# A change to a kernel

A Trainium2 kernel in raw Bass for eight cores. Each change is traced through the code before it is run; then its result is given, and at the end why.

## The inputs

From the reference program:

~~~python
D_MODEL = 2048
BATCH = 4
SEQ = 2048
DEPTH = 1
DEC_BATCH = 128
DEC_SEQ = 8
PAST_LEN = 16384
PAGE_SIZE = 128
MIX_WIDTH = D_MODEL
GLA_WIDTH = MIX_WIDTH // 2
GMLP_WIDTH = MIX_WIDTH - GLA_WIDTH
GLA_HEADS = 4
GLA_DV = GLA_WIDTH // GLA_HEADS
GLA_DK = GLA_DV // 2
GLA_KEY_WIDTH = GLA_HEADS * GLA_DK
GLA_GATE_RANK = 16
GLA_TAU = 16.0
GLA_CHUNK = 64
GMLP_GROUPS = 8
GMLP_GROUP_DIM = GMLP_WIDTH // GMLP_GROUPS
GMLP_CHUNK = 128
D_FF = -(-8 * D_MODEL // (3 * 256)) * 256
PLE_DIM = 256
EPS = 1e-6
IN_SIZES = (GLA_KEY_WIDTH, GLA_KEY_WIDTH, GLA_WIDTH, GLA_WIDTH, GLA_GATE_RANK, GMLP_WIDTH, GMLP_WIDTH)
IN_WIDTH = sum(IN_SIZES)
kernel_name = 'hybrid_gla_gmlp_step'
def setup_inputs(seed: int = 0) -> dict:
    key = jax.random.key(seed)
    ks = jax.random.split(key, 26)
    def nrm(k, shape, scale):
        return jax.random.normal(k, shape, jnp.float32) * scale
    def gain(k, shape):
        return 1.0 + nrm(k, shape, 0.02)
    return {
        'x_prompt': nrm(ks[0], (BATCH, SEQ, D_MODEL), 1.0),
        'x_sample': nrm(ks[1], (DEC_BATCH, DEC_SEQ, D_MODEL), 1.0),
        'state_gla': nrm(ks[2], (DEPTH, DEC_BATCH, GLA_HEADS, GLA_DK, GLA_DV), 0.3),
        'p_prompt': nrm(ks[3], (DEPTH, BATCH, SEQ, PLE_DIM), 1.0),
        'p_sample': nrm(ks[4], (DEPTH, DEC_BATCH, DEC_SEQ, PLE_DIM), 1.0),
        'g_mix': gain(ks[5], (DEPTH, D_MODEL)),
        'w_in': nrm(ks[6], (DEPTH, D_MODEL, IN_WIDTH), D_MODEL ** -0.5),
        'w_a2': nrm(ks[7], (DEPTH, GLA_GATE_RANK, GLA_KEY_WIDTH), GLA_GATE_RANK ** -0.5),
        'b_a': nrm(ks[8], (DEPTH, GLA_KEY_WIDTH), 0.1),
        'g_gla_norm': gain(ks[9], (DEPTH, GLA_HEADS, GLA_DV)),
        'g_gmlp_ln': gain(ks[10], (DEPTH, GMLP_WIDTH)),
        'b_gmlp_ln': nrm(ks[11], (DEPTH, GMLP_WIDTH), 0.02),
        'w_s': nrm(ks[12], (DEPTH, GMLP_GROUPS, GMLP_CHUNK, GMLP_CHUNK), 0.5 * GMLP_CHUNK ** -0.5),
        'b_s': 1.0 + nrm(ks[13], (DEPTH, GMLP_GROUPS, GMLP_CHUNK), 0.1),
        'g_gmlp_out': gain(ks[14], (DEPTH, GMLP_WIDTH)),
        'w_out': nrm(ks[15], (DEPTH, MIX_WIDTH, D_MODEL), MIX_WIDTH ** -0.5),
        'g_ffn': gain(ks[16], (DEPTH, D_MODEL)),
        'w_ffn_in': nrm(ks[17], (DEPTH, D_MODEL, 2 * D_FF), D_MODEL ** -0.5),
        'w_ffn_out': nrm(ks[18], (DEPTH, D_FF, D_MODEL), D_FF ** -0.5),
        'w_ple': nrm(ks[19], (DEPTH, PLE_DIM, D_MODEL), PLE_DIM ** -0.5),
        'g_ple': gain(ks[20], (DEPTH, D_MODEL)),
        'g_ple_gate': gain(ks[21], (DEPTH, D_MODEL)),
        'w_ple_gate': nrm(ks[22], (DEPTH, D_MODEL, D_MODEL), D_MODEL ** -0.5),
        'g_final': gain(ks[23], (D_MODEL,)),
    }
~~~

## The kernel

This version passes the check below. Parts that the changes do not touch are left out, as marked.

~~~python
import numpy as np
import concourse.bass as bass
import concourse.mybir as mybir
from concourse.bass_utils import run_bass_kernel_spmd
from contextlib import ExitStack
import types
F32 = mybir.dt.float32
BF16 = mybir.dt.bfloat16
AF = mybir.ActivationFunctionType
ALU = mybir.AluOpType
AX = mybir.AxisListType
D = 2048
NPT = 8
NT = 9
NTOK = NT * 128
# ... lines 16 to 27 left out
def _snap(fn, depth=0):
    if not isinstance(fn, types.FunctionType) or depth > 4:
        return fn
    cl = fn.__closure__
    if not cl:
        return fn
    cells = []
    for c in cl:
        try:
            v = c.cell_contents
        except ValueError:
            cells.append(c)
# ... lines 40 to 42 left out
        cells.append(types.CellType(v))
    g = types.FunctionType(fn.__code__, fn.__globals__, fn.__name__, fn.__defaults__, tuple(cells))
    g.__kwdefaults__ = fn.__kwdefaults__
    return g
class Buf:
    __slots__ = ("name", "w", "r", "dsem", "dcnt", "dcls", "alias", "dead")
    def __init__(self, name):
# ... lines 50 to 52 left out
        self.dsem = None
# ... lines 54 to 57 left out
class Op:
    __slots__ = ("kind", "e", "fn", "reads", "writes", "kb", "cost", "prev", "nb", "boost", "tab", "dl")
    def __init__(self, kind, e, fn, reads, writes, kb, cost, prev, nb, boost):
        self.boost = boost
        self.tab = None
        self.dl = None
        self.kind, self.e, self.fn, self.reads, self.writes = kind, e, fn, reads, writes
        self.kb, self.cost, self.prev, self.nb = kb, cost, prev, nb
class Sched:
    def __init__(self, nc, es):
        self.nc = nc
        self.es = es
        self.eng = {"pe": nc.tensor, "act": nc.scalar, "dve": nc.vector, "pool": nc.gpsimd, "sp": nc.sync}
        self.sem = {e: es.enter_context(nc.semaphore("sem_" + e)) for e in self.eng}
        self.cnt = {e: 0 for e in self.eng}
        self.waited = {e: {} for e in self.eng}
        self.dsems = []
        self.pend = []
        self.efree = {}
        self.nsem = 0
        self.nb = 0
        self.space = []
        self.bst = 0.0
        self.dl = None
    def buf(self, name, rng=None):
        b = Buf(name)
        if rng is not None:
            tid, lo, hi = rng
            b.alias = [o for (t2, l2, h2, o) in self.space if t2 != tid and l2 < hi and lo < h2]
            self.space.append((tid, lo, hi, b))
        return b
    def bufs(self, n, name, rngs=None):
        return [self.buf("%s%d" % (name, i), None if rngs is None else rngs[i]) for i in range(n)]
    def _touch(self, bl):
        prev = []
        for b in bl:
            if b.dead:
                raise RuntimeError("buffer %s is used after its memory was given away" % b.name)
            if b.alias:
                prev.extend(b.alias)
                for o in b.alias:
                    o.dead = True
                b.alias = None
        return prev
    def op(self, e, fn, reads=(), writes=(), cost=None, boost=0.0, tab=None):
        if cost is None:
            cost = {"pe": 0.6, "act": 0.6, "dve": 0.7, "pool": 1.2, "sp": 0.2}[e]
        prev = self._touch(list(reads) + list(writes))
        self.pend.append(Op("op", e, _snap(fn), list(reads), list(writes), None, float(cost), prev, 0, boost + self.bst))
        self.pend[-1].tab = tab
        self.pend[-1].dl = self.dl
    def dma(self, e, out, in_, reads=(), writes=(), key=None, after=(), boost=0.0):
        kb = key if key is not None else (writes[0] if writes else reads[0])
        nb = 4.0
        for s in in_.shape:
            nb *= s
# ... lines 114 to 119 stand in the diff
            if w.get(sem, 0) < val:
                self.eng[e].wait_ge(sem, val)
                w[sem] = val
    def _deps(self, o):
        deps = {}
        def add(d):
            for s, v in d.items():
                if deps.get(s, 0) < v:
                    deps[s] = v
        for b in o.reads:
            add(b.w)
        for b in o.writes:
            add(b.w)
            add(b.r)
        for b in o.prev:
# ... lines 135 to 147 left out
    def _emit(self, o):
        e = o.e
        if o.kind == "op":
            self._wait(e, self._deps(o))
            ins = o.fn()
            self.cnt[e] += 1
            ins.then_inc(self.sem[e], 1)
            self._commit((self.sem[e], self.cnt[e]), o.reads, o.writes)
            return
        kb = o.kb
        cls = "sw" if e == "pool" else "hw"
        if kb.dsem is not None and kb.dcls != cls:
            raise RuntimeError("buffer %s used as DMA key from both DGE kinds" % kb.name)
        if kb.dsem is None:
            self.nsem += 1
            kb.dsem = self.es.enter_context(self.nc.semaphore("ds%s%d" % (cls, self.nsem)))
            kb.dcls = cls
# ... lines 165 to 171 stand in the diff
        self.pend = []
        n = len(ops)
        if n == 0:
            return
        lastw, readers, lastkey = {}, {}, {}
        deps = [set() for _ in range(n)]
        for i, o in enumerate(ops):
            d = deps[i]
            for b in o.prev:
                if id(b) in lastw:
                    d.add(lastw[id(b)])
                d.update(readers.get(id(b), ()))
            for b in o.reads:
                if id(b) in lastw:
# ... lines 186 to 190 left out
            if o.kb is not None:
                if id(o.kb) in lastkey:
                    d.add(lastkey[id(o.kb)])
                lastkey[id(o.kb)] = i
            for b in o.reads:
                readers.setdefault(id(b), []).append(i)
# ... lines 197 to 200 left out
        order = list(range(n))
# ... lines 202 to 205 left out
    def _order(self, ops, deps):
# ... lines 207 to 209 left out
        for i, d in enumerate(deps):
            for j in d:
                users[j].append(i)
        bl = [0.0] * n
        for i in range(n - 1, -1, -1):
# ... lines 215 to 218 left out
            own = ops[i].cost + (ops[i].nb / DMA_RATE if ops[i].kind == "dma" else 0.0)
# ... lines 220 to 223 left out
        slack = 0.0 if any(o.dl is not None for o in ops) else SLACK
        ready = {i: 0.0 for i in range(n) if ndep[i] == 0}
        while ready:
            bt = None
            cand = []
            for i, rt in ready.items():
# ... lines 230 to 235 left out
                cand.append((t, u, i))
# ... lines 237 to 239 left out
            for (t, u, i) in cand:
                if u <= bt + slack:
                    k = (-1e4 - bl[i] if ops[i].dl is None else ops[i].dl, i)
# ... lines 243 to 247 left out
            if o.kind == "dma":
                efree[o.e] = bt + (1.1 if o.e == "pool" else 0.42)
                if o.nb < 7e4:
                    fin[i] = bt + o.cost + o.nb / DMA_RATE
                me, ot = ("dma_sw", "dma_hw") if o.e == "pool" else ("dma_hw", "dma_sw")
                t0 = max(bt, efree.get(me, 0.0))
                full = o.nb / DMA_RATE
# ... lines 255 to 259 left out
                if o.nb >= 7e4:
# ... lines 261 to 266 left out
            order.append(i)
# ... lines 268 to 282 left out
    def finish(self):
        self.flush()
        deps = {self.sem[e]: self.cnt[e] for e in self.eng if self.cnt[e] > 0}
        for kb in self.dsems:
            deps[kb.dsem] = kb.dcnt
        for e in self.eng:
            self._wait(e, dict(deps))
class Region:
    tid = 0
    def __init__(self, t, lo, hi):
        self.t, self.lo, self.hi = t, lo // 4, hi // 4
        self.l, self.r = self.lo, self.hi
    def T(self, shape, dt, side="l"):
        p = shape[0]
        n = 1
        for s in shape[1:]:
            n *= s
        words = (n * (2 if dt == BF16 else 4) + 3) // 4
        words = (words + 7) // 8 * 8
        if side == "l":
            off = self.l
            self.l += words
        else:
            self.r -= words
            off = self.r
        assert self.l <= self.r, "region overflow: %d bytes over" % ((self.l - self.r) * 4)
        ap = self.t[0:p, off:off + words]
        if dt == BF16:
            ap = ap.bitcast(BF16)
        ap = ap[:, 0:n]
        if len(shape) == 3:
            ap = ap.rearrange("p (a b) -> p a b", a=shape[1])
        elif len(shape) == 4:
            ap = ap.rearrange("p (a b c) -> p a b c", a=shape[1], b=shape[2])
        Region.tid += 1
        return ap, (Region.tid, off * 4, (off + words) * 4)
# ... lines 319 to 322 left out
def part(rng, off, n):
    return (rng[0], rng[1] + off, rng[1] + off + n)
# ... lines 325 to 332 left out
TAB = {AF.Exp: "exp", AF.Ln: "exp", AF.Silu: "silu", AF.Gelu_apprx_tanh: "gelu", AF.Sigmoid: "sig"}
def build_nc():
    nc = bass.Bass("TRN2", target_bir_lowering=False)
    def din(name, shape):
        return nc.dram_tensor(name, list(shape), F32, kind="ExternalInput").ap()
    def dout(name, shape):
        return nc.dram_tensor(name, list(shape), F32, kind="ExternalOutput").ap()
    xm = din("xm", [NTOK, D])
    xp = din("xp", [NPREV * 128, D])
    pmT = din("pmT", [NT, 128, 2, 128])
# ... lines 343 to 363 left out
    w_pg = din("w_pg", [4, 4, 128, 2048])
    g_fin = din("g_fin", [D])
    y = dout("y", [NTOK, D])
    spo = dout("spo", [128, 4, 256])
    sso = dout("sso", [16, 128, 4, 256])
    vso = dout("vso", [128, 1024])
    with ExitStack() as es:
        S = Sched(nc, es)
        KB = 1024
        TOTAL = 207 * KB
        arena = nc.alloc_sbuf_tensor("arena", [128, TOTAL // 4], F32)
        RO = Region(arena, 0, 18 * KB)
        RM = Region(arena, 18 * KB, 36 * KB)
        RC = Region(arena, 0, 36 * KB)
        RA = Region(arena, 36 * KB, 72 * KB)
# ... lines 379 to 387 stand in the diff
            while True:
                i = rr["pf"]
                rr["pf"] = (i + 1) % 6
                if Bpf[i] not in held:
                    return pf[i], Bpf[i]
        def nextpb():
            i = rr["pb"]
            rr["pb"] = (i + 1) % 2
            return pb[i], Bpb[i]
        def run_streams(*gens):
            gl = [g for g in gens if g is not None]
            while gl:
                for g in list(gl):
                    try:
                        next(g)
                    except StopIteration:
                        gl.remove(g)
        def ACT(out, in_, func, reads, writes, n, ptr=0, **kw):
            S.op("act", lambda: nc.scalar.activation(out=out, in_=in_, func=func, **kw), reads=reads, writes=writes,
                 cost=c_act(n, ptr) + (0.17 if "accum_out" in kw else 0.0), tab=TAB.get(func))
        def ACOPY(out, in_, reads, writes, n):
            S.op("act", lambda: nc.scalar.copy(out=out, in_=in_), reads=reads, writes=writes, cost=c_act(n))
        def DCOPY(out, in_, reads, writes, n, rate=1):
            S.op("dve", lambda: nc.vector.tensor_copy(out=out, in_=in_), reads=reads, writes=writes, cost=c_dve(n, rate))
        def TT(out, a, b, op, reads, writes, n, rate=1):
            S.op("dve", lambda: nc.vector.tensor_tensor(out=out, in0=a, in1=b, op=op), reads=reads, writes=writes,
                 cost=c_dve(n, rate))
        def PTT(out, a, b, op, reads, writes, n):
            S.op("pool", lambda: nc.gpsimd.tensor_tensor(out=out, in0=a, in1=b, op=op), reads=reads, writes=writes,
                 cost=c_pool(n))
        def STT(out, a, s, b, op0, op1, reads, writes, n):
            S.op("dve", lambda: nc.vector.scalar_tensor_tensor(out=out, in0=a, scalar=s, in1=b, op0=op0, op1=op1),
                 reads=reads, writes=writes, cost=c_dve(n))
        def TS(out, a, s1, s2, op0, op1, reads, writes, n, rate=1):
            if s2 is None:
                S.op("dve", lambda: nc.vector.tensor_scalar(out=out, in0=a, scalar1=s1, scalar2=None, op0=op0),
                     reads=reads, writes=writes, cost=c_dve(n, rate))
            else:
                S.op("dve", lambda: nc.vector.tensor_scalar(out=out, in0=a, scalar1=s1, scalar2=s2, op0=op0, op1=op1),
                     reads=reads, writes=writes, cost=c_dve(n, rate))
        def RSTD(out, in_, reads, writes):
            S.op("act", lambda: nc.scalar.activation(out=out, in_=in_, func=AF.Sqrt, bias=EPS, scale=1.0), reads=reads, writes=writes,
# ... lines 430 to 437 left out
        def dense(out_ap, lhs, rhs, nk, reads, writes, n):
            MM([(out_ap, lhs(k), rhs(k), k == 0, k == nk - 1) for k in range(nk)], reads, writes, c_mm(nk, n))
        def TRN(jobs, reads, writes):
# ... lines 441 to 444 left out
            S.op("pe", f, reads=list(reads) + [Bid], writes=writes, cost=0.066 * len(jobs))
        ring_tile = []
        for i in range(4):
# ... lines 448 to 450 left out
            ring_tile.append((t, r[1], r[2]))
        ring_key = S.bufs(4, "ringkey")
        chkey = {0: S.bufs(4, "chkey0"), 3: S.bufs(4, "chkey3")}
        def ring_load(i, src, tag, after=()):
            t, lo, hi = ring_tile[i]
            Region.tid += 1
            b = S.buf("w_" + tag, (Region.tid, lo, hi))
            S.dma("pool", t.rearrange("p (q k) n -> p q (k n)", q=4), src.rearrange("q p n -> p q n"), writes=[b],
                  key=ring_key[i], after=after)
            return t, b
        def win(i, c, tag, after=()):
            return ring_load(i, w_tok[c], tag, after)
        def win_ch(i, src, tag, after=((), (), (), ())):
            lo = ring_tile[i][1]
            Region.tid += 1
            t4 = ring_tile[i][0].rearrange("p k n -> p (k n)").rearrange("p (c k n) -> p c k n", c=4, k=16)
            bs = S.bufs(4, "w_%s_" % tag, [(Region.tid, lo + 4096 * c, lo + 4096 * (c + 1)) for c in range(4)])
            for c in range(4):
                S.dma("pool", t4[:, c, :, :], src[c], writes=[bs[c]], key=chkey[i][c], after=after[c])
            return t4, bs
        def bcast(gt, Bg, vec):
            S.dma("sp", gt, vec.partition_broadcast(128), writes=[Bg])
        ident, r_ = MI.T([128, 128], BF16)
# ... lines 474 to 476 left out
        tri, r_ = MI.T([128, 128], F32)
        Btri = S.buf("tri", r_)
        blk, r_ = MI.T([128, 128], F32)
        Bblk = S.buf("blk", r_)
        ET, r_ = MI.T([128, 16], F32)
# ... lines 482 to 489 left out
        m1 = RA.mark()
        RA.l = RA.lo + 8192
        identf, r_ = RA.T([128, 128], F32)
# ... lines 493 to 506 left out
        walow4, r_ = MI.T([128, 16, 128], BF16)
        Bwalow4 = S.buf("walow4", r_)
        dset(walow4, Bwalow4, 0.0, 1.2)
        walow, r_ = RO.T([128, 16, 16], F32)
        RO.release((RO.lo, RO.hi))
        Bwalow = S.buf("walow", r_)
        S.dma("sp", walow, w_al, writes=[Bwalow], boost=8000.0)
# ... lines 514 to 516 left out
        wa2b, r_ = MI.T([128, 128], F32)
        Bwa2 = [S.buf("wa2b", r_)]
        onec, r_ = MI.T([128, 1], F32)
# ... lines 520 to 522 left out
        m128, r_ = MI.T([128, 512], BF16)
# ... lines 524 to 526 left out
        m8, r_ = MI.T([128, 128], BF16)
# ... lines 528 to 530 left out
        Sf, r_ = MI.T([128, 4, 256], F32)
        BSf = S.bufs(2, "Sf", [part(r_, 0, 2048), part(r_, 2048, 2048)])
        Sb, r_ = MI.T([128, 4, 256], BF16)
        BSb = S.buf("Sb", r_)
        cols, r_ = MI.T([128, 120], F32)
# ... lines 536 to 539 left out
        Bcm = S.bufs(4, "cm", [r_] * 4)
        BcC = S.bufs(3, "cC", [r_] * 3)
        BFd = S.buf("Fd", r_)
        BG0 = S.buf("G0", r_)
        dsm, r_ = MI.T([128, 4, 16], F32)
        Bdsm = S.buf("dsm", r_)
        pcol, r_ = MI.T([128, 8], F32)
# ... lines 547 to 549 left out
        def norm_p1(src, Bsrc, gain, Bg, xn, Bxn, ss, Bss):
            Bxn = list(Bxn)
            ACT(xn, src, AF.Square, Bsrc, Bxn + [Bss], D, scale=float(D) ** -0.5, accum_out=ss[:, 0:1])
            RSTD(ss[:, 1:2], ss[:, 0:1], [Bss], [Bss])
            STT(xn, src, ss[:, 1:2], gain, ALU.mult, ALU.mult, list(Bsrc) + [Bss, Bg], Bxn, D)
        def norm_p2(xn, Bxn, dst, Bdst, eng=("act", "dve")):
            Bxn = list(Bxn)
            for half in range(2):
                bank, Bb = nextpb()
                TRN([(bank[:, j * 128:(j + 1) * 128], xn[:, (half * 8 + j) * 128:(half * 8 + j + 1) * 128]) for j in range(8)],
                    [Bxn[half % len(Bxn)]], [Bb])
                src = bank[:].rearrange("p (k t) -> p k t", k=8)
                if eng[half] == "act":
                    ACOPY(dst(half), src, [Bb], [Bdst[half]], 1024)
                else:
                    DCOPY(dst(half), src, [Bb], [Bdst[half]], 1024, 2)
        def trans_to(jobs_src, Bsrc, dst, Bdst, eng, n):
# ... lines 567 to 569 left out
            if len(dst.shape) == 3:
                src = src.rearrange("p (a b) -> p a b", a=dst.shape[1])
            if eng == "act":
# ... lines 573 to 576 left out
        gmix, r_ = MI.T([128, D], F32)
        Bgmix = S.bufs(4, "gmix", [part(r_, 2048 * i, 2048) for i in range(4)])
        xs, Bxs = [], []
        for i in range(8):
            t_, r_ = (MI, RING[3], RING[1], RING[2])[i // 2].T([128, D], F32)
            xs.append(t_)
            Bxs.append(S.buf("xs%d" % i, r_))
        for i in (1, 2, 3):
            RING[i].release((RING[i].lo, RING[i].hi))
        sw, Bsw = [], []
        for i in range(4):
            t_, r_ = MI.T([128, 2], F32)
            sw.append(t_)
            Bsw.append(S.buf("sw%d" % i, r_))
        xnP, r_ = RC.T([128, 8, D], BF16)
        BxnP = S.bufs(8, "xnP", [part(r_, 4096 * i, 4096) for i in range(8)])
# ... lines 593 to 595 left out
        Bkd[1] = S.bufs(2, "kd1_", [r_] * 2)
        kdtok[0], r_ = MI.T([128, 4, 512], BF16)
        Bkd[0] = S.bufs(2, "kd0_", [r_] * 2)
        UT, r_ = MI.T([128, 4, 512], BF16)
        BUT = S.bufs(4, "UT", [part(r_, 1024 * i, 1024) for i in range(4)])
        grow, r_ = RA.T([128, 512], F32)
        Bgrow = S.buf("grow", r_)
        onerow, r_ = RA.T([128, 128], F32)
        Bonerow = S.buf("onerow", r_)
        RA.release(m1)
        apT, r_ = RA.T([128, 8, 16, 128], BF16)
        psl = lambda t: (t + 4) % 8
        BapT = [S.bufs(2, "apT%d_" % i, [part(r_, 4096 * psl(i), 2048), part(r_, 4096 * psl(i) + 2048, 2048)]) for i in range(8)]
        RA.release((RA.lo, RA.hi))
        RC.release((RC.lo, RC.hi))
        dset(onerow, Bonerow, 1.0)
        alowT, r_ = MI.T([128, 512], F32, "r")
        Balow = S.buf("alowT", r_)
        la, r_ = MI.T([128, 4, 512], F32, "r")
        Bla = S.bufs(4, "la", [part(r_, 2048 * i, 2048) for i in range(4)])
        ekT, r_ = MI.T([128, 4, 512], BF16, "r")
        BekT = S.bufs(4, "ekT", [part(r_, 1024 * i, 1024) for i in range(4)])
        eqT, r_ = MI.T([128, 4, 512], BF16, "r")
        BeqT = S.buf("eqT", r_)
        m_kd = MI.r
        alowS, r_ = MI.T([128, 128], F32, "r")
        BalowS = S.buf("alowS", r_)
        laS, r_ = MI.T([128, 4, 128], F32, "r")
        BlaS = S.bufs(4, "laS", [part(r_, 512 * i, 512) for i in range(4)])
        ekS, r_ = MI.T([128, 4, 128], BF16, "r")
        BekS = S.bufs(4, "ekS", [part(r_, 256 * i, 256) for i in range(4)])
        eqS, r_ = MI.T([128, 4, 128], BF16, "r")
# ... lines 628 to 664 left out
        for n_ in range(8):
# ... lines 666 to 718 left out
        for n_ in range(4):
            prev_norm(n_)
        d1 = prev_decay(1)
        for n_ in range(4, 8):
# ... lines 723 to 752 left out
        aT, r_ = RA.T([128, NT, 16, 128], BF16)
# ... lines 754 to 767 left out
        kT, r_ = MI.T([128, 4, 1024], BF16)
        BkT = [S.bufs(4, "kT%d_" % g, [r_] * 4) for g in range(2)]
        qT, r_ = MI.T([128, 4, 1024], BF16)
        BqT = [S.bufs(4, "qT%d_" % g, [r_] * 4) for g in range(2)]
        ktok, r_ = MI.T([128, 8, 512], BF16)
        Bktok = S.bufs(4, "ktok", [part(r_, 2048 * i, 2048) for i in range(4)])
        kTs, r_ = MI.T([128, 4, 128], BF16)
        BkT.append(S.bufs(4, "kTs", [r_] * 4))
        kTe, r_ = MI.T([128, 4, 128], BF16)
        BkTe = S.buf("kTe", r_)
        qTs, r_ = MI.T([128, 4, 128], BF16)
        BqT.append(S.bufs(4, "qTs", [r_] * 4))
        ktoks, r_ = MI.T([128, 512], BF16)
        Bktoks = S.buf("ktoks", r_)
        vtoks, r_ = MI.T([128, 1024], BF16)
        Bvtoks = S.bufs(2, "vtoks", [r_] * 2)
        vtok, r_ = RM.T([128, 8, 1024], BF16)
# ... lines 785 to 850 left out
        def pair(shape, dt, name, nsub=None, side="r", reg=None, n=2):
# ... lines 852 to 874 left out
        o_s, r_ = RO.T([128, 1024], F32)
# ... lines 876 to 879 left out
        attbs, r_ = MI.T([128, 4, 128], BF16, "r")
# ... lines 881 to 937 left out
        ggla, r_ = MI.T([128, 1024], F32, "r")
# ... lines 939 to 942 left out
        ojunk, r_ = MI.T([128, 256], BF16, "r")
# ... lines 944 to 947 left out
        Tt, r_ = MI.T([128, 4, 256], F32, "r")
        BTt = S.bufs(2, "Tt", [part(r_, 0, 2048), part(r_, 2048, 2048)])
        catO, r_ = RO.T([128, NT, 8, 128], BF16)
# ... lines 951 to 960 left out
        def o_out(t, o2, Bo2):
            i = t % 2
            os_, Bos = oss[i], Boss[i]
            for h in range(4):
                ACT(ojunk, o2[h // 2][:, (h % 2) * 256:(h % 2 + 1) * 256], AF.Square, [Bo2[h // 2]], [Bojunk, Bos], 256,
                    scale=1.0 / 16, accum_out=os_[:, h:h + 1])
# ... lines 967 to 1005 left out
        gu, r_ = RM.T([128, NT, 1024], BF16)
# ... lines 1007 to 1013 left out
        glnbc, r_ = MI.T([128, 1024], F32, "r")
        Bgl = [S.buf("glnbc", r_)]
        blnbc, r_ = MI.T([128, 1024], F32, "r")
        Bgl.append(S.buf("blnbc", r_))
        goutbc, r_ = MI.T([128, 1024], F32, "r")
# ... lines 1019 to 1022 left out
        ws8, r_ = MI.T([128, 8, 8], F32, "r")
        Bws8 = S.buf("ws8", r_)
        S.dma("sp", ws8, w_sTs, writes=[Bws8])
        bT, r_ = MI.T([128, 16], F32, "r")
        BbT = S.buf("bT", r_)
        S.dma("sp", bT, b_sT, writes=[BbT])
        WT, r_ = MI.T([128, 8, 128], BF16, "r")
        BWT = S.buf("WT", r_)
        Wblk, r_ = MI.T([128, 8, 128], BF16, "r")
        BWblk = S.buf("Wblk", r_)
        vn, Bvn = pair([128, 1024], BF16, "vn")
        st, r_ = MI.T([128, 7, NT], F32, "r")
# ... lines 1035 to 1038 left out
        wsb, r_ = MI.T([128, 8, 128], F32, "r")
# ... lines 1040 to 1042 left out
        def spatial_weights():
            TT(WT, wsb, tri.unsqueeze(1).to_broadcast([128, 8, 128]), ALU.mult, [Bwsb, Btri] + Bgv[1], [BWT], 1024)
            for g in range(8):
                TT(Wblk[:, g, :].rearrange("p (j t) -> p j t", j=16), ws8[:, g, :].unsqueeze(1).to_broadcast([128, 16, 8]),
                   blk.rearrange("p (j t) -> p j t", j=16), ALU.mult, [Bws8, Bblk] + Bgv[1], [BWblk], 128)
        BcatM = S.bufs(NT, "catM")
        catM = gu.rearrange("p t (k j) -> p t k j", k=8)
        def stage_a(t):
            for half in range(2):
                bank, Bb = tok_proj(t, Wvg[half])
                ACT(gv[t][:, half * 512:(half + 1) * 512], bank[:], AF.Gelu_apprx_tanh, [Bb], [Bgv[t][half], Bst[t][half]],
                    512, accum_out=st[:, half, t:t + 1])
            ACT(vn[t % 2], gv[t], AF.Square, Bgv[t], [Bvn[t % 2], Bst[t][2]], 1024, scale=1.0 / 32, accum_out=st[:, 2, t:t + 1])
        def stage_s(t0, t1):
# ... lines 1057 to 1059 left out
            TT(col(3), col(0), col(1), ALU.add, bb(0) + bb(1), bb(3), t1 - t0)
            TS(col(3), col(3), 1.0 / 1024, None, ALU.mult, None, bb(3), bb(3), t1 - t0)
            TT(col(4), col(3), col(3), ALU.mult, bb(3), bb(4), t1 - t0)
            TT(col(4), col(2), col(4), ALU.subtract, bb(2) + bb(4), bb(4), t1 - t0)
            RSTD(col(5), col(4), bb(4), bb(5))
        def stage_b(t):
# ... lines 1066 to 1068 left out
            TS(g_, g_, st[:, 3, t:t + 1], st[:, 5, t:t + 1], ALU.subtract, ALU.mult, Bg_ + [Bst[t][3], Bst[t][5]], Bg_, 1024, 2)
            if t < 7:
                PTT(g_, g_, glnbc, ALU.mult, Bg_ + [Bgl[0]], Bg_, 1024)
            else:
                TT(g_, g_, glnbc, ALU.mult, Bg_ + [Bgl[0]], Bg_, 1024)
            if sample:
                TT(g_, g_, blnbc, ALU.add, Bg_ + [Bgl[1]], Bg_, 1024)
                S.dma("sp", vso, g_, reads=Bg_, key=Bg_[0])
                ACOPY(vn[vi], g_, Bg_, [Bvn[vi]], 1024)
            else:
                TT(vn[vi], g_, blnbc, ALU.add, Bg_ + [Bgl[1]], [Bvn[vi]], 1024)
# ... lines 1080 to 1083 left out
        def stage_c(t):
# ... lines 1085 to 1090 left out
            for g in range(8):
                STT(mr[mi][:, g * 128:(g + 1) * 128], mb[g // 4][0][:, (g % 4) * 128:(g % 4 + 1) * 128],
                    bT[:, (8 if sample else 0) + g:(8 if sample else 0) + g + 1], gu[:, t, g * 128:(g + 1) * 128], ALU.add, ALU.mult,
                    [mb[g // 4][1], BbT, Bgu[t][g // 4]], [Bmr[mi][g]], 128)
            s_, Bs_ = st2[mi], Bst2[mi]
            ACT(mn[mi], mr[mi], AF.Square, Bmr[mi], [Bmn[mi], Bs_], 1024, scale=1.0 / 32, accum_out=s_[:, 0:1])
            RSTD(s_[:, 1:2], s_[:, 0:1], [Bs_], [Bs_])
            STT(mn[mi], mr[mi], s_[:, 1:2], goutbc, ALU.mult, ALU.mult, Bmr[mi] + [Bs_, Bgl[2]], [Bmn[mi]], 1024)
        def stage_d(t):
            mi = t % 2
            trans_to([mn[mi][:, j * 128:(j + 1) * 128] for j in range(8)], [Bmn[mi]], catM[:, t, :, :], [BcatM[t]] + Bgu[t], "act", 1024)
        for t in range(NT):
# ... lines 1103 to 1110 left out
        for t in range(NT):
            if t + 1 < NT:
# ... lines 1113 to 1117 left out
        stage_d(NT - 1)
        Wo += [ring_load(0, w_out[2], "o2"), ring_load(3, w_out[3], "o3")]
        RA.release((RA.lo, RA.hi))
        MI.release((m_keep[0], MI.hi))
        gffn, r_ = MI.T([128, D], F32)
# ... lines 1123 to 1125 left out
        h, Bh = [], []
        for t in range(NT):
            if t < 4:
                t_, r_ = RA.T([128, D], F32)
            else:
                t_, r_ = MI.T([128, D], F32, "r")
            h.append(t_)
            Bh.append(S.bufs(4, "h%d_" % t, [r_] * 4))
            S.dma("sp", t_, xm[t * 128:(t + 1) * 128, :], writes=Bh[t])
        bcast(gffn, Bgffn, g_ffn)
        def cat(t, k):
            return catO[:, t, k, :] if k < 8 else catM[:, t, k - 8, :]
        def o_proj(t, db):
            bank, Bb = nextpf()
            dense(bank[:], lambda k: cat(t, k), lambda k: Wo[db][0][:, k, :], 16, [Wo[db][1], BcatO[t], BcatM[t]], [Bb], 512)
            hs = h[t][:, db * 512:(db + 1) * 512]
            TT(hs, bank[:], hs, ALU.add, [Bb, Bh[t][db]], [Bh[t][db]], 512)
        for t in range(NT):
            for db in range(2):
                o_proj(t, db)
        f1 = {}
        def ld_f1(u):
            i = 1 + u % 2
            t_, lo, hi = ring_tile[i]
            Region.tid += 1
            half = (hi - lo) // 2
            bb = [S.buf("f1_%d_%d" % (u, v), (Region.tid, lo + v * half, lo + (v + 1) * half)) for v in range(2)]
            t4 = t_.rearrange("p k (a n) -> p (k a n)", a=2).rearrange("p (v k n) -> p v k n", v=2, k=16)
            for v in range(2):
                S.dma("pool", t4[:, v, :, :].rearrange("p (q k) n -> p q (k n)", q=2), w_f1[u, v].rearrange("q p n -> p q n"), writes=[bb[v]],
                      key=f1key[i - 1][v])
            f1[u] = (t4, bb)
        f1key = [S.bufs(2, "f1key%d" % i) for i in range(2)]
        f2 = {}
        def ld_f2(fb):
            i = 0 if fb % 2 == 0 else 3
            t_, lo, hi = ring_tile[i]
            Region.tid += 1
            b = S.buf("f2_%d" % fb, (Region.tid, lo, hi))
            t3 = t_.rearrange("p k n -> p (k n)").rearrange("p (j n) -> p j n", j=4)
            S.dma("pool", t3, w_f2[fb].rearrange("j p n -> p j n"), writes=[b], key=ring_key[i])
# ... lines 1167 to 1169 left out
        Bf = [[BcatO[t], BcatM[t]] for t in range(NT)]
        def f_norm1(t):
            norm_p1(h[t], Bh[t], gffn, Bgffn, xf[t % 2], [Bxf[t % 2]], sf[t % 2], Bsf[t % 2])
        def f_norm2(t):
            norm_p2(xf[t % 2], [Bxf[t % 2]], lambda hf: (catO if hf == 0 else catM)[:, t, :, :], Bf[t])
        for t in range(NT):
            for db in range(2, 4):
                o_proj(t, db)
# ... lines 1178 to 1180 left out
        f_norm2(NT - 1)
        def fTv(k, t0, t1):
            return (catO if k < 8 else catM)[:, t0:t1, k % 8, :]
# ... lines 1184 to 1186 left out
        fss, r_ = MI.T([128, NT, 6], F32)
        Bfss = S.bufs(NT, "fss", [r_] * NT)
        m_tail = MI.mark()
        hT, BhT = [], []
        for i in range(2):
            t_, r_ = MI.T([128, 4, NTOK], BF16, "r" if i == 0 else "l")
            hT.append(t_)
            BhT.append([S.bufs(3, "hT%d_%d_" % (i, j), [r_] * 3) for j in range(4)])
# ... lines 1195 to 1199 left out
        def ffn1(fb):
            hi = fb % 2
            for uu in range(2):
                u = fb * 2 + uu
                slot, Bs = f1[u]
                for c in range(2):
                    j = uu * 2 + c
                    for gi, (t0, t1) in enumerate(groups):
                        n = (t1 - t0) * 128
                        rd = [b for t in range(t0, t1) for b in Bf[t]]
                        gb, Bgb = nextpf()
                        dense(gb[:, 0:n].rearrange("p (t j) -> p t j", j=128), lambda k: slot[:, 0, k, c * 128:(c + 1) * 128],
                              lambda k: fTv(k, t0, t1), 16, [Bs[0]] + rd, [Bgb], n)
                        ub, Bub = nextpf()
                        dense(ub[:, 0:n].rearrange("p (t j) -> p t j", j=128), lambda k: slot[:, 1, k, c * 128:(c + 1) * 128],
# ... lines 1215 to 1218 left out
                        TT(hT[hi][:, j, t0 * 128:t1 * 128], ub[:, 0:n], sg[i][:, 0:n], ALU.mult, [Bub, Bsg[i]], [BhT[hi][j][gi]], n)
                if u + 2 < 2 * NFB:
                    ld_f1(u + 2)
        def ffn2(fbs, t, sq=None):
            gi = t // 3
            for db in range(4):
                bk, Bbk = nextpf()
                jobs, rd = [], []
                for fb in fbs:
                    hi = fb % 2
                    rd += [f2[fb][1]] + [BhT[hi][j][gi] for j in range(4)]
                    for j in range(4):
                        jobs.append((bk[:], hT[hi][:, j, t * 128:(t + 1) * 128], f2[fb][0][:, j, db * 512:(db + 1) * 512],
                                     len(jobs) == 0, len(jobs) == 4 * len(fbs) - 1))
                MM(jobs, rd, [Bbk], c_mm(len(jobs), 512))
                hs = h[t][:, db * 512:(db + 1) * 512]
                TT(hs, bk[:], hs, ALU.add, [Bbk, Bh[t][db]], [Bh[t][db]], 512)
                if sq is not None:
                    ACT(bk[:], hs, AF.Square, [Bh[t][db]], [Bbk, sq[1]], 512, scale=float(D) ** -0.5, accum_out=sq[0][:, db:db + 1])
        ffn1(0)
        for fb in range(NFB - 2):
            ffn1(fb + 1)
            for t in range(NT):
# ... lines 1242 to 1250 left out
        pg3 = [c_[:, 5:9, :, :].rearrange("p t k j -> p (t k j)").rearrange("p (k n) -> p k n", k=8) for c_ in (catO, catM)]
        Bpg3 = S.bufs(2, "w_pg3_")
        for v in range(2):
            S.dma("pool", pg3[v].rearrange("p (q k) n -> p q (k n)", q=2), w_pg[3, 2 * v:2 * v + 2].rearrange("q p n -> p q n"),
                  writes=[Bpg3[v]] + [(BcatO, BcatM)[v][t] for t in range(5, 9)])
        Wpg[3] = (pg3, Bpg3)
        for t in range(NT):
# ... lines 1258 to 1260 left out
        MI.l, MI.r = m_tail[0], MI.hi - 5 * 8 * KB // 4
        gpl, r_ = MI.T([128, D], F32)
        Bgpl = S.buf("gpl", r_)
        xg, Bxg = [None] * 2, [None] * 2
        xg[1], r_ = MI.T([128, D], BF16)
        Bxg[1] = S.buf("xg1", r_)
        RA.l = RA.lo + 4 * 8 * KB // 4
        xg[0], r_ = RA.T([128, D], BF16)
        Bxg[0] = S.buf("xg0", r_)
        gpg, r_ = MI.T([128, D], F32)
        Bgpg = S.buf("gpg", r_)
        bcast(gpg, Bgpg, g_pg)
        bcast(gpl, Bgpl, g_ple)
        gsl = lambda t: t if t < 5 else t - 5
        def g_norm1(t):
            s_, Bs_ = fss[:, t, :], Bfss[t]
            S.op("dve", lambda: nc.vector.reduce_sum(out=s_[:, 4:5], in_=s_[:, 0:4], axis=AX.X), reads=[Bs_], writes=[Bs_], cost=0.2)
# ... lines 1278 to 1289 stand in the diff
                at(3.5 * t + 5 if t == 0 else T0 + TP * (t - 1), g_norm1, t)
                at(3.5 * t + 6 if t == 0 else T0 + TP * (t - 1) + 1, g_norm2, t)
        wple, r_ = MI.T([128, 2, D], BF16, "r")
        Bwple = S.buf("wple", r_)
        S.dma("pool", wple, w_ple.rearrange("a p n -> p a n"), writes=[Bwple])
        junk, r_ = MI.T([128, 512], BF16, "r")
        Bjunk = S.buf("junk", r_)
        RING[0].release((RING[0].lo, RING[0].hi))
        sig, Bsig = pair([128, 512], F32, "sig", None, "l", RING[0], 4)
        gfin, r_ = RING[0].T([128, D], F32)
        Bgfin = S.buf("gfin", r_)
        bcast(gfin, Bgfin, g_fin)
        scn = [0]
        sigs = {}
        def gate(t, db):
            i = scn[0] % 4
            scn[0] += 1
            w, Bw = Wpg[db]
            gb, Bgb = pf[4 + scn[0] % 2], Bpf[4 + scn[0] % 2]
# ... lines 1309 to 1331 stand in the diff
        def final1(t):
            S.op("dve", lambda: nc.vector.reduce_sum(out=fss[:, t, 4:5], in_=fss[:, t, 0:4], axis=AX.X), reads=[Bfss[t]],
# ... lines 1334 to 1345 stand in the diff
        order_ = (0, 1, 3, 2)
        for t in range(NT):
            b = T0 + TP * t
            at(b, gate, t, order_[0])
# ... lines 1350 to 1365 stand in the diff
        S.finish()
        print("[kernel] sems %d; engine op counts %s" % (S.nsem, S.cnt))
    return nc
_NC_CACHE = {}
def kernel(x_prompt, x_sample, state_gla, p_prompt, p_sample, g_mix, w_in, w_a2, b_a, g_gla_norm, g_gmlp_ln, b_gmlp_ln,
           w_s, b_s, g_gmlp_out, w_out, g_ffn, w_ffn_in, w_ffn_out, w_ple, g_ple, g_ple_gate, w_ple_gate, g_final):
    f = lambda a: np.ascontiguousarray(np.asarray(a, dtype=np.float32))
    x_prompt, x_sample, state_gla, p_prompt, p_sample = f(x_prompt), f(x_sample), f(state_gla), f(p_prompt), f(p_sample)
    wsT = np.ascontiguousarray(f(w_s).reshape(8, 128, 128).transpose(2, 0, 1))
    bsT = f(b_s).reshape(8, 128).T
    win = f(w_in).reshape(D, 5136)
    blocks = lambda w, n: np.ascontiguousarray(w.reshape(16, 128, -1, n).transpose(2, 1, 0, 3))
    quart = lambda w: np.ascontiguousarray(w.reshape(4, 4, 128, -1, 512).transpose(3, 0, 2, 1, 4)).reshape(-1, 4, 128, 2048)
    wa2b = np.zeros((128, 128), np.float32)
    for c in range(4):
# ... lines 1381 to 1398 left out
    for c in range(8):
# ... lines 1400 to 1405 left out
        m = {"xm": np.ascontiguousarray(xm), "xp": np.ascontiguousarray(xp), "pmT": np.ascontiguousarray(pmm.reshape(NT, 128, 2, 128).transpose(0, 3, 2, 1)),
             "st0": np.ascontiguousarray(state_gla[0, 16 * c:16 * c + 16].transpose(0, 2, 1, 3))}
        m.update(shared)
        in_maps.append(m)
# ... lines 1410 to 1412 left out
    res = run_bass_kernel_spmd(nc, in_maps, core_ids=list(range(8)))
# ... lines 1414 to 1416 left out
    sp = np.zeros((1, 4, 4, 128, 256), np.float32)
    ss = np.zeros((1, 128, 4, 128, 256), np.float32)
    vs = np.zeros((1, 128, 8, 1024), np.float32)
    for c in range(8):
# ... lines 1421 to 1424 left out
        if half == 1:
            sp[0, b] = np.asarray(r[c]["spo"]).transpose(1, 0, 2)
        ss[0, 16 * c:16 * c + 16] = np.asarray(r[c]["sso"]).transpose(0, 2, 1, 3)
        vs[0, 16 * c:16 * c + 16] = np.asarray(r[c]["vso"]).reshape(16, 8, 1024)
    return (y_prompt, y_sample, sp, ss, vs)
~~~

## The check

Each version is built for the chip and then run in the instruction-level simulator with its race detector on. The run must end, and the outputs must be finite and agree with the reference within bounds. A version can fail by a data race, a semaphore race, a deadlock, NaN or inf, wrong values, a read of memory that it has not written, or a refusal by the build. The simulator fills memory that was never written with NaN and refuses most reads of bytes that still belong to an earlier tile.

## Change 1, to the kernel above

~~~diff
--- before.py
+++ after.py
@@ -114,6 +114,11 @@
         prev = self._touch(list(reads) + list(writes)) + [b for b in after]
         self.pend.append(Op("dma", e, (out, in_), list(reads), list(writes), kb, 2.6, prev, nb, boost + self.bst))
         self.pend[-1].dl = self.dl
+    def dmaT(self, out, in_, reads=(), writes=()):
+        nb = 2.0 * in_.shape[0] * in_.shape[1]
+        prev = self._touch(list(reads) + list(writes))
+        self.pend.append(Op("dma", "sp", (out, in_, True), list(reads), list(writes), writes[0], 4.0, prev, nb, self.bst))
+        self.pend[-1].dl = self.dl
     def _wait(self, e, deps):
         w = self.waited[e]
         for sem, val in deps.items():
@@ -165,7 +170,10 @@
             self.dsems.append(kb)
         self._wait(e, self._deps(o))
         kb.dcnt += 16
-        self.eng[e].dma_start(out=o.fn[0], in_=o.fn[1]).then_inc(kb.dsem, 16)
+        if len(o.fn) == 3:
+            self.eng[e].dma_start(out=o.fn[0], in_=o.fn[1], transpose=True).then_inc(kb.dsem, 16)
+        else:
+            self.eng[e].dma_start(out=o.fn[0], in_=o.fn[1]).then_inc(kb.dsem, 16)
         self._commit((kb.dsem, kb.dcnt), o.reads, o.writes)
     def flush(self):
         ops = self.pend
@@ -379,9 +387,11 @@
         RING = [Region(arena, (72 + 16 * i) * KB, (88 + 16 * i) * KB) for i in range(4)]
         MI = Region(arena, 136 * KB, TOTAL)
         pf = [es.enter_context(nc.psum_tensor("pf%d" % i, [128, 512], F32)) for i in range(6)]
-        pb = [es.enter_context(nc.psum_tensor("pb%d" % i, [128, 1024], BF16)) for i in range(2)]
-        Bpf = S.bufs(6, "pf")
-        Bpb = S.bufs(2, "pb")
+        for i in range(6, 8):
+            pf.append(es.enter_context(nc.psum_tensor("pf%d" % i, [128, 512], F32)))
+        pb = [pf[i][:].bitcast(BF16) for i in range(6, 8)]
+        Bpf = S.bufs(8, "pf")
+        Bpb = Bpf[6:8]
         rr = {"pf": 0, "pb": 0}
         held = set()
         def nextpf():
@@ -1278,12 +1288,17 @@
             RSTD(s_[:, 5:6], s_[:, 4:5], [Bs_], [Bs_])
             STT(xg[t % 2], h[t], s_[:, 5:6], gpg, ALU.mult, ALU.mult, list(Bh[t]) + [Bs_, Bgpg], [Bxg[t % 2]], D)
         def g_norm2(t):
-            norm_p2(xg[t % 2], [Bxg[t % 2]], lambda hf: (catO if hf == 0 else catM)[:, gsl(t), :, :], Bf[gsl(t)], ("act", "dve"))
+            if t < 2:
+                norm_p2(xg[t % 2], [Bxg[t % 2]], lambda hf: (catO if hf == 0 else catM)[:, gsl(t), :, :], Bf[gsl(t)], ("act", "dve"))
+            else:
+                for hf in range(2):
+                    S.dmaT((catO, catM)[hf][:, gsl(t), :, :], xg[t % 2][:, hf * 1024:(hf + 1) * 1024], [Bxg[t % 2]], [Bf[gsl(t)][hf]])
         def at(d, f, *a):
             S.dl = d
             f(*a)
             S.dl = None
-        T0, TP = 31.2, 17.2
+        ZT = 4
+        T0, TP = 31.2, 15.8
         for t in range(NT):
             at(3.5 * t, ffn2, [NFB - 1], t, (fss[:, t, :], Bfss[t]))
             if t < 5:
@@ -1309,23 +1324,43 @@
             dense(gb[:], lambda k: fTv(k, gsl(t), gsl(t) + 1), lambda k: w[k // 8][:, k % 8, :], 16, Bw + Bf[gsl(t)], [Bgb], 512)
             ACT(sig[i], gb[:], AF.Sigmoid, [Bgb], [Bsig[i]], 512)
             sigs[(t, db)] = i
+        PEB = (0, 1, 2, 3, 6, 7)
+        zb, Bzb = {}, {}
+        def pebank(t, db):
+            i = PEB[(4 * t + db) % 6]
+            return pf[i][:], Bpf[i]
+        def zbuf(t):
+            if t not in zb and t - 2 in zb:
+                zb[t], Bzb[t] = zb[t - 2], Bzb[t - 2]
+            elif t not in zb:
+                RA.l = RA.lo + (t - ZT) * 8 * KB // 4
+                zb[t], r_ = RA.T([128, D], F32)
+                Bzb[t] = S.bufs(4, "z%d_" % t, [part(r_, 2048 * q, 2048) for q in range(4)])
+            return zb[t], Bzb[t]
         def pe(t):
             p_, Bp_ = pT[t % 2], BpT[t % 2]
             s_, Bs_ = pst[t % 2], Bpst[t % 2]
             S.dma("pool", p_, pmT[t], writes=[Bp_])
             for db in range(4):
-                pk, Bpk = pf[db], Bpf[db]
-                dense(pk[:], lambda k: p_[:, k, :], lambda k: wple[:, k, db * 512:(db + 1) * 512], 2, [Bp_, Bwple], [Bpk], 512)
-                ACT(junk, pk[:], AF.Square, [Bpk], [Bjunk, Bs_], 512, scale=float(D) ** -0.5, accum_out=s_[:, db:db + 1])
+                pk, Bpk = pebank(t, db)
+                dense(pk, lambda k: p_[:, k, :], lambda k: wple[:, k, db * 512:(db + 1) * 512], 2, [Bp_, Bwple], [Bpk], 512)
+                ACT(junk, pk, AF.Square, [Bpk], [Bjunk, Bs_], 512, scale=float(D) ** -0.5, accum_out=s_[:, db:db + 1])
             S.op("dve", lambda: nc.vector.reduce_sum(out=s_[:, 4:5], in_=s_[:, 0:4], axis=AX.X), reads=[Bs_], writes=[Bs_], cost=0.2)
             RSTD(s_[:, 5:6], s_[:, 4:5], [Bs_], [Bs_])
             for db in range(4):
-                pk, Bpk = pf[db], Bpf[db]
-                STT(pk[:], pk[:], s_[:, 5:6], gpl[:, db * 512:(db + 1) * 512], ALU.mult, ALU.mult, [Bpk, Bs_, Bgpl], [Bpk], 512)
+                pk, Bpk = pebank(t, db)
+                o_, Bo_ = pk, Bpk
+                if t >= ZT:
+                    z_, Bz_ = zbuf(t)
+                    o_, Bo_ = z_[:, db * 512:(db + 1) * 512], Bz_[db]
+                STT(o_, pk, s_[:, 5:6], gpl[:, db * 512:(db + 1) * 512], ALU.mult, ALU.mult, [Bpk, Bs_, Bgpl], [Bo_], 512)
         def mix(t, db):
             i = sigs[(t, db)]
-            pk, Bpk = pf[db], Bpf[db]
-            TT(sig[i], pk[:], sig[i], ALU.mult, [Bpk, Bsig[i]], [Bsig[i]], 512)
+            if t < ZT:
+                pk, Bpk = pebank(t, db)
+            else:
+                pk, Bpk = zb[t][:, db * 512:(db + 1) * 512], Bzb[t][db]
+            TT(sig[i], pk, sig[i], ALU.mult, [Bpk, Bsig[i]], [Bsig[i]], 512)
             hs = h[t][:, db * 512:(db + 1) * 512]
             TT(hs, hs, sig[i], ALU.add, [Bsig[i], Bh[t][db]], [Bh[t][db]], 512)
             ACT(sig[i], hs, AF.Square, [Bh[t][db]], [Bsig[i], Bfss[t]], 512, scale=float(D) ** -0.5, accum_out=fss[:, t, db:db + 1])
@@ -1334,12 +1369,25 @@
                  writes=[Bfss[t]], cost=0.2)
             RSTD(fss[:, t, 5:6], fss[:, t, 4:5], [Bfss[t]], [Bfss[t]])
         def final2(t):
-            w = 1024 if t < 8 else 512
-            for q in range(D // w):
-                hs = h[t][:, q * w:(q + 1) * w]
-                Bhh = Bh[t][q * w // 512:(q + 1) * w // 512]
-                STT(hs, hs, fss[:, t, 5:6], gfin[:, q * w:(q + 1) * w], ALU.mult, ALU.mult, Bhh + [Bfss[t], Bgfin], Bhh, w)
-                S.dma("sp" if q % 2 == 0 or t < 8 else "act", y[t * 128:(t + 1) * 128, q * w:(q + 1) * w], hs, reads=Bhh, key=Bhh[0])
+            for q in range(2):
+                hs = h[t][:, q * 1024:(q + 1) * 1024]
+                Bhh = Bh[t][2 * q:2 * q + 2]
+                STT(hs, hs, fss[:, t, 5:6], gfin[:, q * 1024:(q + 1) * 1024], ALU.mult, ALU.mult, Bhh + [Bfss[t], Bgfin], Bhh, 1024)
+                S.dma("sp", y[t * 128:(t + 1) * 128, q * 1024:(q + 1) * 1024], hs, reads=Bhh, key=Bhh[0])
+        def last_gain(db):
+            hs = h[NT - 1][:, db * 512:(db + 1) * 512]
+            PTT(hs, hs, gfin[:, db * 512:(db + 1) * 512], ALU.mult, [Bh[NT - 1][db], Bgfin], [Bh[NT - 1][db]], 512)
+        def last_out(db, eng):
+            t = NT - 1
+            hs = h[t][:, db * 512:(db + 1) * 512]
+            B_ = [Bh[t][db]]
+            if eng == "act":
+                ACT(hs, hs, AF.Copy, B_ + [Bfss[t]], B_, 512, 1, scale=fss[:, t, 5:6])
+            elif eng == "dve":
+                TS(hs, hs, fss[:, t, 5:6], None, ALU.mult, None, B_ + [Bfss[t]], B_, 512, 2)
+            else:
+                STT(hs, hs, fss[:, t, 5:6], gfin[:, db * 512:(db + 1) * 512], ALU.mult, ALU.mult, B_ + [Bfss[t], Bgfin], B_, 512)
+            S.dma("act" if eng == "act" else "sp", y[t * 128:(t + 1) * 128, db * 512:(db + 1) * 512], hs, reads=B_, key=B_[0])
         def to_sqrt(b):
             S.op("act", lambda: nc.scalar.activation(out=pst[0][:, 4:5], in_=pst[0][:, 4:5], func=AF.Sqrt, bias=EPS, scale=1.0),
                  reads=[Bpst[0], b], writes=[Bpst[0]], cost=0.2, tab="sqrt")
@@ -1350,16 +1398,26 @@
             if t == 0:
                 for n_, db in enumerate(order_[1:]):
                     at(b + 3.5 * n_ + 3.5, gate, t, db)
-            at(b + 4.5 if t else b + 12, pe, t)
-            at(b + 9, mix, t, order_[0])
+            last = t == NT - 1
+            if t < ZT:
+                at(b + 1.5 if t else b + 12, pe, t)
+            if t + 1 < NT and t >= ZT - 1:
+                at(b + 9.2, pe, t + 1)
+            at(b + (4.5 if last else 9), mix, t, order_[0])
             for n_, db in enumerate(order_[1:]):
                 if t > 0:
                     at(b + 3.5 * n_ + 3.5, gate, t, db)
-                at(b + 3.5 * n_ + 10, mix, t, db)
-            if t == NT - 1:
+                at(b + 3.5 * n_ + (8 if last else 10), mix, t, db)
+                if last and n_ < 3:
+                    at(b + 3.5 * n_ + 8.1, last_gain, order_[n_])
+            if last:
                 at(b + TP - 1, to_sqrt, Bsig[sigs[(t, order_[3])]])
-            at(b + TP + 5.5 if t < 8 else b + TP + 8, final1, t)
-            at(b + TP + 22 if t < 8 else b + TP + 9, final2, t)
+                at(b + TP + 4, final1, t)
+                for db, eng in zip((order_[3], order_[0], order_[1], order_[2]), ("stt", "act", "dve", "act")):
+                    at(b + TP + 5, last_out, db, eng)
+            else:
+                at(b + TP + 5.5, final1, t)
+                at(b + TP + (22 if t < 7 else 7), final2, t)
             if t + 5 < NT:
                 at(T0 + TP * (t + 4), g_norm1, t + 5)
                 at(T0 + TP * (t + 4) + 1, g_norm2, t + 5)
~~~

### Trace

1. Hunks in order.
 - `dmaT`: a new "dma" op on `"sp"` with a 3-tuple `fn`, key `writes[0]`.
 - `_emit`: a 3-tuple goes out with `transpose=True`, +16 on `kb.dsem`.
 - PSUM: `pb0/pb1` are dropped, `pf6/pf7` are allocated, `pb` becomes bf16 views of them, `Bpb = Bpf[6:8]`.
 - `g_norm2`: for t ≥ 2 two DMA transposes `xg` → `catO`/`catM` slot. `ZT = 4`, `TP` 17.2 → 15.8.
 - `pe`/`mix`: banks rotate through `PEB`; from t = 4 the scaled result goes to `zbuf` in RA.
 - `final2`, `last_gain`, `last_out`: the last tile is finished on three engines.
 - Main loop: `pe(t+1)` is called within iteration t from t = 3.

2. PSUM size. Eight fp32 `[128, 512]` tensors take 8 × 2 KiB, all 8 banks, as six plus two bf16 `[128, 1024]` did. `pf[i][:].bitcast(BF16)` is an AP `[128, 1024]`; `bank[:, j * 128:(j + 1) * 128]` and `bank[:]` slice it. `nextpf` still counts `% 6`, so ordinary tiles stay in 0..5. Bank and Buf correspond one to one, so an access to 6 or 7 through `pb` and through `PEB` meets the same Buf.

3. Transposes. `xg` is bf16, the source is `[128, 1024]`, the target an SBUF `[128, 8, 128]` slice. The Trainium skill's DMA page asks for HWDGE, an SBUF destination, a 2-byte dtype, a partition count in multiples of 16 and 32-byte alignment. `"sp"` is HWDGE; `T` rounds to 8 words (32 bytes), and a slot is 2048 bytes. All of them are on one stream, so the warning against two transposing streams is not met by the printed lines. How a 3-D output is accepted is not shown; the natural result, element (p, k, j) from source row j, column k*128+p, is what `norm_p2` delivers.

4. Keys of the transposes. Key `Bf[gsl(t)][hf]` is `BcatO` or `BcatM` of slots 0..4, at most ten new semaphores, class "hw". The printed `pg3` load uses `writes[0] = Bpg3[v]` as key, so there is no class clash there. The total semaphore count cannot be formed from the printed lines. `_deps` adds the written Buf's `w` and `r`, so a transpose into slot 0 for t = 5 follows the gates that read slot 0. `gate` reads both halves through `Bf[gsl(t)]`.

5. What fixes the dependency order? `at` is `S.dl = d`, `f(*a)`, `S.dl = None`: the function runs at once and appends to `pend`. `flush` takes `ops = self.pend` and walks `enumerate(ops)` with `lastw`/`readers`. Hence dependencies follow call order, and `dl` only ranks ready ops. A later-called reader of a bank always sees the last earlier-called writer, whatever the deadlines.

6. `zbuf` memory. t = 4: `RA.l = RA.lo`, 8 KiB, on h[0]. t = 5: on h[1]. t = 6, 7, 8 reuse z4, z5, z6 = z4. h[0]'s last use is `final2(0)`, called in iteration 0; `zbuf(4)` is first called in iteration 3, and the alias list makes the write follow its store DMA. h[1] ends in iteration 1, before iteration 4. The tile `xg[0]` sits at RA.lo + 32 KiB, clear of both. For reuse, `pe(6)` runs in iteration 5, after `mix(4)` in iteration 4. This holds.

7. PE banks: who reads and who overwrites? `i = PEB[(4 * t + db) % 6]`, `PEB = (0, 1, 2, 3, 6, 7)`.
 - t = 0: indices 0,1,2,3 → banks 0,1,2,3.
 - t = 1: 4,5,0,1 → 6,7,0,1.
 - t = 2: 2,3,4,5 → 2,3,6,7.
 - t = 3: 0,1,2,3 → 0,1,2,3.
 - t = 4: 16,17,18,19 mod 6 = 4,5,0,1 → 6,7,0,1.
 For t = 0..2, `pe(t)` is called in its own iteration and all `mix(t, ·)` in that same iteration, before `pe(t+1)`. No overlap of lifetimes in call order.

8. Iteration t = 3, by hand. `gate(3, 0)`. `t < ZT` holds: `pe(3)` fills banks 0..3 and, since 3 < ZT, its STT writes back in place (`o_, Bo_ = pk, Bpk`); the scaled result of tile 3 lives only in these banks. Next, `t + 1 < NT and t >= ZT - 1` is 4 < 9 and 3 ≥ 3, so `pe(4)` is called now. Its db = 2 runs `dense` into bank 0 and db = 3 into bank 1, each starting with `k == 0`, which overwrites. Its STT sends tile 4's result to `z_`, leaving the raw products of tile 4 in banks 0 and 1.

9. Only then comes `at(b + 9, mix, 3, 0)`. With `t < ZT` it takes `pebank(3, 0)` = bank 0 and does `TT(sig[i], pk, sig[i], ALU.mult, ...)`. Bank 0's last writer in call order is `pe(4)`, db = 2. Does the deadline 9 against 9.2 rescue it? No: step 5 makes the mix depend on that write, so it is held until after it. `mix(3, 1)` reads bank 1, last written by `pe(4)`, db = 3. `mix(3, 3)` and `mix(3, 2)` read banks 3 and 2, untouched by `pe(4)`.

10. Effect. Columns 0..1023 of tile 3 get gate × (unnormalised tile-4 product, columns 1024..2047) in place of gate × (tile 3's normalised, gained PLE). These are unrelated numbers of order one. They enter `h[3]`, and through `fss` the final norm spoils the whole of that tile's rows. The values are finite and initialised, and every access is ordered by semaphores, so neither a race nor NaN follows.

11. Later trips. t = 4: `pe(5)` uses indices 20..23 mod 6 = 2,3,4,5, and `mix(4)` reads z4, not PSUM; clean. t = 7: `pe(8)` writes z4's memory after `mix(6)`; clean.

12. Tail. `order_ = (0, 1, 3, 2)`. `last_gain` covers db 0, 1, 3, each called after its own mix's Square, so the sum of squares sees ungained values. `last_out` gives db 2 "stt" (gain included), 0 "act", 1 "dve", 3 "act": gain once each. GpSimd touches SBUF only. `ACT ... scale=fss[:, t, 5:6]` is a `[128, 1]` pointer scale, which the ScalarE page allows. Output keys are "hw" on both queues.

13. Weighing. Certain on any schedule: `pe(4)` takes banks 0 and 1 before `mix(3)` has read them. Possible but unsupported: a build refusal of the 3-D transpose output or of the semaphore count. The forecast is a run that ends cleanly, with wrong prompt rows for tile 3.

Verdict before the run: it gives wrong values (chance of passing: 5 in 100).

### Result

The version failed with a data race.

~~~text
PsumBankConflict: PSUM bank conflict (core 0): Activation READ(pf0) and the earlier DVE READ(pf0) both use PSUM bank 0, partitions 0-31, and nothing orders them: the earlier instruction is DVE instruction #1129 and engine Activation is only synchronized with DVE instructions through #1124.
Prior Instruction I-15534 : DVE TensorTensor out=[dt.float32@arena_set+18432:[[52992, 128], [1, 512]]] in=[dt.float32@pf0_set:[[512, 128], [1, 512]], dt.float32@arena_set+18432:[[52992, 128], [1, 512]]] op=AluOpType.mult  update:S[sem_dve]++1
Current Instruction I-15559 : ACT Activation out=[dt.bfloat16@arena_set+80896:[[105984, 128], [1, 512]], dt.float32@arena_set+35138:[[52992, 128], [1, 1]]] in=[dt.float32@pf0_set:[[512, 128], [1, 512]], 0, 0.02209708691207961, 0] func=ActivationFunctionType.Square  update:S[sem_act]++1
~~~

## Trying a fix

Steps 8 and 9 found it; step 10 wrongly excluded a race. The DVE TensorTensor on pf0 is `mix(3, 0)`; the Activation is the Square of `pe(4)`, db = 2. Both wait only for that `dense`. `pe(4)` must be called after the mixes of tile 3.

~~~diff
--- before.py
+++ after.py
@@ -1402,6 +1402,4 @@
             if t < ZT:
                 at(b + 1.5 if t else b + 12, pe, t)
-            if t + 1 < NT and t >= ZT - 1:
-                at(b + 9.2, pe, t + 1)
             at(b + (4.5 if last else 9), mix, t, order_[0])
             for n_, db in enumerate(order_[1:]):
@@ -1411,4 +1409,6 @@
                 if last and n_ < 3:
                     at(b + 3.5 * n_ + 8.1, last_gain, order_[n_])
+            if t + 1 < NT and t >= ZT - 1:
+                at(b + 9.2, pe, t + 1)
             if last:
                 at(b + TP - 1, to_sqrt, Bsig[sigs[(t, order_[3])]])
~~~

`pe(4)` now finds `mix(3, 0)` and `mix(3, 1)` as readers of banks 0 and 1, so its `dense` waits for them and its Square follows. From t = 4 the mixes read `zb`, so the later call changes only order. The emitted order still respects the dependencies, and no memory is added. The build accepted the transposes; their element order and the three-engine tail remain unproved, a modest risk. Chance of passing: 86 in 100.

The patched version passed the check.

The pass confirms that calling `pe(4)` after `mix(3, ·)` removes the conflict and gives right values; the patched version was not run on a chip. In the cause, "Both wait only for that `dense`" holds for bank 0 alone: "`reads`" of the mix includes `Bsig[i]`. The patch cures the fault: on banks 0 and 1 `pe(4)` now follows `mix(3, 0)` and `mix(3, 1)`, an order that sharing those banks requires.

## Why change 1 failed

`_deps` gives a read only `add(b.w)`, so two readers of one Buf get no edge, while the Trainium skill's PSUM page counts ScalarE and VectorE reads of one bank and quadrant at the same time as a collision, which mostly returns wrong data. Before the change the in-place `STT` put a tile's mix after its `Square`, and the next `pe` followed all mixes. On a chip tile 3 would also mix tile 4's products.

The trace in hindsight. Step 10 went wrong: "every access is ordered by semaphores, so neither a race nor NaN follows." Steps 8 and 9 had found the misplaced `pe(4)` and the overwritten banks 0 and 1, but followed only the write before the mix. Nothing was checked between `mix(3, 0)` and the reader of that write on the other engine, the `Square`.

For t ≥ `ZT` the `STT` writes `z_` and no longer the bank, and `pe(4)` was called before `mix(3, ·)`. Thus neither an in-place write nor the call order stood between the two reads.

Step 13 forecast a run that ends cleanly with wrong values, although the conflict stops the run earlier. The wrong values follow from the code as a second fault of the failing version. In the patched version the later call gives tile 3 its own products again, and the outputs agree with the reference.

To carry over. When a change moves an in-place PSUM result elsewhere or calls the next tile's producer earlier, check that something orders every pair of readers of one bank and quadrant on different engines, since a tracker that adds only `b.w` for reads puts no edge between them and PSUM treats such reads at the same time as a collision.
